# A change to a kernel

A Trainium2 kernel in Tile. Each change is traced through the code before it is run; then its result is given, and at the end why.

## The inputs

From the reference program:

~~~python
D_MODEL = 1024
BATCH = 1
SEQ = 512
DEPTH = 2
HEAD_DIM = 64
N_GROUP_HEADS = 4
GROUP_WIDTH = N_GROUP_HEADS * HEAD_DIM
MIX_WIDTH = 4 * GROUP_WIDTH
MLA_Q_RANK = 256
MLA_KV_RANK = 128
MLA_NOPE = 64
MLA_ROPE = 32
MLA_V = 64
SWA_KV_HEADS = 2
SWA_WINDOW = 128
IDX_HEADS = 8
IDX_DIM = 32
DSA_TOPK = 256
FOX_HEADS = 4
D_FF = 4 * D_MODEL
ROPE_THETA = 10000.0
Q_BLOCK = 128
EPS = 1e-6
IN_SPLITS = (
    MLA_Q_RANK, MLA_KV_RANK, MLA_ROPE,
    GROUP_WIDTH, SWA_KV_HEADS * HEAD_DIM, SWA_KV_HEADS * HEAD_DIM,
    GROUP_WIDTH, GROUP_WIDTH, GROUP_WIDTH, IDX_HEADS * IDX_DIM, IDX_DIM, IDX_HEADS,
    GROUP_WIDTH, GROUP_WIDTH, GROUP_WIDTH, FOX_HEADS,
)
IN_WIDTH = sum(IN_SPLITS)
DEPTH_2 = 1
HEADS_PER_GROUP = 8
ATTN_GROUPS = ((128, 1), (512, 4), (2048, 16))
N_GROUPS = len(ATTN_GROUPS)
N_ATTN_HEADS = N_GROUPS * HEADS_PER_GROUP
ATTN_WIDTH = HEADS_PER_GROUP * HEAD_DIM
QKV_WIDTH = N_GROUPS * 3 * ATTN_WIDTH
BLOCK = 128
POOL_WINDOWS = (2, 4, 8, 16)
def setup_inputs(seed=0):
    out = dict(first_inputs(seed))
    for name, value in second_inputs(seed + 1).items():
        if name != "x":
            out[name + "_2"] = value
    return out
def setup_inputs(seed=0):
    import zlib
    import numpy as np
    out = dict(_drawn_inputs(seed))
    spreads = {}
    factors = {'mla_q_norm': 8.0,
     'mla_kv_norm': 6.039,
     'swa_sinks': 8.0,
     'fox_b_f': 2.867,
     'norm_g_2': 3.683,
     'b_ada_2': 8.0,
     'pool_scale_2': 3.308}
    for name, (base, spread) in spreads.items():
        noise = np.random.default_rng([zlib.crc32(name.encode()), seed]).standard_normal(out[name].shape)
        drawn = base * np.exp(spread * noise) if base else spread * noise
        out[name] = __import__('jax').numpy.asarray(drawn.astype(out[name].dtype))
    for name, factor in factors.items():
        out[name] = (out[name] * factor).astype(out[name].dtype)
    return out
~~~

## The kernel

This version passes the check below. Parts that the changes do not touch are left out, as marked.

~~~python
import math
from contextlib import ExitStack
import numpy as np
import concourse.bass as bass
import concourse.tile as tile
from concourse import mybir
from concourse._compat import with_exitstack
from concourse.masks import make_identity
F32 = mybir.dt.float32
F32R = mybir.dt.float32r
AF = mybir.ActivationFunctionType
ALU = mybir.AluOpType
PSUM = bass.MemoryType.PSUM
DRAM = bass.MemoryType.DRAM
P = 128
S = 512
NB = S // P
D = 1024
KD = D // P
DFF = 4096
HALF = 512
NEG = -1.0e30
TAKEN = -3.0e38
EPS = 1e-6
TOPK = 128
SEGS, MIXES, PBUFS, PTS, VS = 4, 4, 3, 2, 8
QKS, V2S, PB2, B2S, GATES, PT2 = 8, 8, 2, 8, 4, 2
AHEAD, RAWS, HIS, TMPS, HALVES = 2, 3, 4, 3, 4
FIRST = 3
BANKS = {"acc": 2, "tq": 1, "tp": 2, "sc": 2, "pv": 1}
HEADS2 = ((0, 0), (0, 1), (1, 0), (1, 1), (2, 0), (2, 1), (1, 2), (2, 2), (0, 2))
FULL = ((0,), (1, 3), (2,))
BAND = ((0, 2), (1, 3))
A_Q, A_KV, A_KR = 0, 256, 384
B_Q, B_K, B_V = 416, 672, 800
C_Q, C_K, C_V = 928, 1184, 1440
C_I, C_W = 1696, 1984
D_Q, D_K, D_V, D_F = 1992, 2248, 2504, 2760
IN_W = 2764
I_N = D_Q - C_I
QKV2, Z2, U2, ZP2, GA2, GP2 = 0, 4608, 5120, 5632, 6144, 7168
def f(ap):
    return ap.bitcast(F32)
def halves(ap):
    return ap[:, :HALF], ap[:, HALF:]
class Kern:
    def __init__(self, ctx, tc, t):
        self.ctx, self.tc, self.nc, self.t = ctx, tc, tc.nc, t
        self.n = 0
        nc = self.nc
        E = ctx.enter_context
        self.const = E(tc.tile_pool(name="const", bufs=1))
        self.xp = E(tc.tile_pool(name="xp", bufs=1))
        self.hp = E(tc.tile_pool(name="hp", bufs=1))
        self.wp = E(tc.tile_pool(name="wp", bufs=1))
        self.tmp = E(tc.tile_pool(name="tmp", bufs=1))
        self.small = E(tc.tile_pool(name="small", bufs=1))
        self.dram = E(tc.tile_pool(name="dram", bufs=1, space=DRAM))
        self.ps = E(tc.tile_pool(name="ps", bufs=2, space=PSUM))
        c = self.const
        nc.scalar.preload_act_table_set("natural_log_exp_and_others")
        self.ident = c.tile([P, P], F32, tag="ident", name="ident")
        make_identity(nc, self.ident)
        self.nident = c.tile([P, P], F32, tag="nident", name="nident")
        nc.vector.tensor_scalar(self.nident, self.ident, -1.0, None, ALU.mult)
        self.x = self.xp.tile([P, NB, D], F32, tag="x", name="x")
        self.plan, self.sent, self.made, self.used = [], 0, 0, 0
        self.raws, self.prepped = {}, {}
        self.whole = set()
        self.turns = 0
        self.lo_engine = nc.gpsimd
    def load_x(self):
        for b in range(NB):
            self.nc.sync.dma_start(self.x[:, b], self.t["x"][0, b * P : (b + 1) * P, :])
            if b == 0:
                g = self.row(self.t["norm1"][0])
                for _ in range(RAWS):
                    self.send()
        return g
    def name(self, s):
        self.n += 1
        return f"{s}_{self.n}"
    def psum(self, tag, cols=HALF):
        return self.ps.tile([P, cols], F32, tag=tag, name=self.name(tag), bufs=BANKS[tag])
    def scratch(self):
        return self.tmp.tile([P, D], F32, tag="tmp", name=self.name("tmp"), bufs=TMPS)
    def half(self):
        return self.tmp.tile([P, S], F32, tag="t2", name=self.name("t2"), bufs=HALVES)
    def stat(self, cols=16):
        return self.small.tile([P, 32], F32, tag="st", name=self.name("st"), bufs=11)[:, :cols]
    def astat(self):
        return self.small.tile([P, NB], F32, tag="sa", name=self.name("sa"), bufs=16)
    def chunk(self, ap):
        return ap.rearrange("(k p) c -> p k c", p=P)
    def send(self):
        ap = self.plan[self.sent]
        kt, cols = ap.shape[1], ap.shape[2]
        raw = self.wp.tile([P, 1024], F32, tag="raw", name=self.name("raw"), bufs=RAWS)
        v = raw[:, : kt * cols].rearrange("p (k c) -> p k c", k=kt)
        self.nc.sync.dma_start(v, ap)
        self.raws[self.sent] = raw
        self.sent += 1
    def make(self):
        n = self.made
        while self.sent < min(len(self.plan), n + 3):
            self.send()
        ap = self.plan[n]
        self.made += 1
        raw = self.raws.pop(n)
        if n in self.whole:
            self.prepped[n] = raw
            return
        kt, cols = ap.shape[1], ap.shape[2]
        m = kt * cols
        hi = self.wp.tile([P, 1024], F32R, tag="whi", name=self.name("whi"), bufs=HIS)[:, :m]
        lo = self.wp.tile([P, 1024], F32R, tag="wlo", name=self.name("wlo"), bufs=HIS)[:, :m]
        raw = raw[:, :m]
        self.nc.scalar.activation(hi, raw, AF.Copy)
        self.lo_engine.tensor_tensor(lo, raw, f(hi), ALU.subtract)
        sh = lambda a: a.rearrange("p (k c) -> p k c", k=kt)
        self.prepped[n] = (sh(hi), sh(lo))
    def weights(self, count=1):
        while self.made < min(len(self.plan), self.used + count + AHEAD):
            self.make()
        got = [self.prepped.pop(self.used + i) for i in range(count)]
        self.used += count
        return got
    def mm3(self, out, lhsT, rhs, first, last):
        mm = self.nc.tensor.matmul
        mm(out, lhsT[0], rhs[0], start=first, stop=False)
        mm(out, lhsT[0], rhs[1], start=False, stop=False)
        mm(out, lhsT[1], rhs[0], start=False, stop=last)
    def split(self, hi, lo, src, scale=None):
        if scale is None:
            self.nc.scalar.activation(hi, src, AF.Copy)
            self.nc.vector.tensor_tensor(lo, src, f(hi), ALU.subtract)
        else:
            self.nc.scalar.activation(hi, src, AF.Copy, scale=scale)
            self.nc.vector.scalar_tensor_tensor(lo, src, scale, f(hi), ALU.mult, ALU.subtract)
    def token_proj(self, hT, chunks, blk, cols):
        out = self.psum("acc")[:, :cols]
        kts = [(c, k) for c in chunks for k in range(c[0].shape[1])]
        for n, (c, k) in enumerate(kts):
            tok = slice(blk * P, (blk + 1) * P)
            self.mm3(
                out,
                (hT[0][:, n, tok], hT[1][:, n, tok]),
                (c[0][:, k], c[1][:, k]),
                n == 0,
                n == len(kts) - 1,
            )
        return out
    def feature_proj(self, hT, chunk, at, tag="acc"):
        out = self.psum(tag)
        kt = chunk[0].shape[1]
        for k in range(kt):
            self.mm3(
                out,
                (chunk[0][:, k, at : at + P], chunk[1][:, k, at : at + P]),
                (hT[0][:, k], hT[1][:, k]),
                k == 0,
                k == kt - 1,
            )
        return out
    def rstd(self, ss, width):
        v = self.stat(ss.shape[1])
        self.nc.vector.tensor_scalar(v, ss, 1.0 / width, EPS, ALU.mult, ALU.add)
        return self.rsqrt(v)
    def rsqrt(self, v):
        nc = self.nc
        n = v.shape[1]
        y, a = self.stat(n), self.stat(n)
        nc.scalar.activation(a, v, AF.Ln)
        nc.scalar.activation(y, a, AF.Exp, scale=-0.5)
        nc.vector.tensor_tensor(a, y, y, ALU.mult)
        nc.vector.tensor_tensor(a, a, v, ALU.mult)
        nc.vector.tensor_scalar(a, a, -0.5, 1.5, ALU.mult, ALU.add)
        nc.vector.tensor_tensor(y, y, a, ALU.mult)
        return y
    def row(self, ap):
        r = self.scratch()
        self.nc.sync.dma_start(r, ap.partition_broadcast(P))
        return r
    def new_hT(self):
        return (
            self.hp.tile([P, KD, S], F32R, tag="hTh", name=self.name("hTh")),
            self.hp.tile([P, KD, S], F32R, tag="hTl", name=self.name("hTl")),
        )
    def norm_to_hT(self, g):
        nc = self.nc
        hT = self.new_hT()
        for b in range(NB):
            h, ss = self.scratch(), self.stat(1)
            nc.scalar.activation(h, self.x[:, b], AF.Square, accum_out=ss)
            r = self.rstd(ss, D)
            nc.vector.scalar_tensor_tensor(h, self.x[:, b], r, g, ALU.mult, ALU.mult)
            self.turn(hT, h, b)
        return hT
    def turn_bank(self):
        self.turns += 1
        return self.psum(("tp", "tq", "tp")[self.turns % 3])
    def turn(self, hT, h, b):
        for q in range(2):
            pt = self.turn_bank()
            for k in range(4):
                at = (q * 4 + k) * P
                self.nc.tensor.transpose(pt[:, k * P : (k + 1) * P], h[:, at : at + P], self.ident)
            o = [t[:, q * 4 : q * 4 + 4, b * P : (b + 1) * P] for t in hT]
            self.split(o[0], o[1], pt.rearrange("p (k c) -> p k c", k=4))
    def rope(self, dst, src, tab, b):
        nc = self.nc
        H, d = src.shape[1], src.shape[2]
        h = d // 2
        full = tab[:, b, 0:d].unsqueeze(1).to_broadcast([P, H, d])
        lo_s = tab[:, b, d : d + h].unsqueeze(1).to_broadcast([P, H, h])
        hi_s = tab[:, b, d + h : 2 * d].unsqueeze(1).to_broadcast([P, H, h])
        t = self.half()[:, : H * d].rearrange("p (a c) -> p a c", a=H)
        nc.vector.tensor_tensor(dst, src, full, ALU.mult)
        nc.vector.tensor_tensor(t[:, :, 0:h], src[:, :, h:d], lo_s, ALU.mult)
        nc.vector.tensor_tensor(t[:, :, h:d], src[:, :, 0:h], hi_s, ALU.mult)
        nc.gpsimd.tensor_tensor(dst, dst, t, ALU.add)
    def seg(self):
        return tuple(
            self.att.tile([P, 4, S], F32R, tag="seg", name=self.name("seg"), bufs=SEGS) for _ in range(2)
        )
    def new_v(self):
        return tuple(
            self.att.tile([P, NB, P], F32R, tag="v", name=self.name("v"), bufs=self.vbufs) for _ in range(2)
        )
    def put_v(self, v, b, src):
        o = [t[:, b].rearrange("p (h c) -> p h c", c=64) for t in v]
        self.split(o[0], o[1], src)
    def pv(self, out, v, j, th, first, last):
        self.mm3(out, tuple(x[:, j] for x in v), th, first, last)
    def softmax(self, hd):
# ... lines 236 to 241 left out
        pb = self.att.tile([P, 1280], F32, tag="p", name=self.name("p"), bufs=PBUFS)
# ... lines 243 to 273 left out
    def new_pt(self):
        return self.att.tile([P, 2, S], F32R, tag="pt", name=self.name("pt"), bufs=self.pts)
# ... lines 276 to 306 left out
    def mix(self):
        return self.att.tile([P, 2, S], F32R, tag="mix", name=self.name("mix"), bufs=MIXES)
# ... lines 309 to 325 left out
        def tok(a, z, kt):
            for k in range(0, KD, kt):
                plan.append(ch(w_in[k * P : min(k + kt, KD) * P, a:z]))
        def out(br):
            for half in range(2):
                plan.append(
                    ch(t["w_out"][l, br * 256 : (br + 1) * 256, half * HALF : (half + 1) * HALF])
                )
# ... lines 334 to 365 left out
    def consts_first(self):
        nc, c, t = self.nc, self.fc, self.t
        def load(name, shape, src):
            o = c.tile(shape, F32, tag=name, name=name)
            nc.sync.dma_start(o, src)
            return o
# ... lines 372 to 377 left out
        self.ones = c.tile([P, P], F32, tag="ones", name="ones")
        nc.vector.memset(self.ones, 1.0)
    def indexer(self, l, hT):
        nc = self.nc
        chunks = self.weights(3)
        kst = self.att.tile([P, S], F32R, tag="nrow", name=self.name("kst"), bufs=1)
        acc = self.att.tile([P, 256 + 384 + 512], F32, tag="dsa", name=self.name("dsa"), bufs=1)
        self.dsa = [(self.causal[:, 384:512], P)]
        offs = (None, 0, 256, 640)
        def rotate(b):
            pj = self.token_proj(hT, chunks, b, I_N)
            r = self.half()
            rv = r[:, 0:288].rearrange("p (a c) -> p a c", a=9)
            self.rope(rv, pj[:, 0:288].rearrange("p (a c) -> p a c", a=9), self.rope32, b)
            if b:
                nc.scalar.copy(r[:, 288:296], pj[:, 288:296])
            return r
        def score(b, r):
# ... lines 396 to 410 left out
            qst = self.att.tile([P, 8, P], F32R, tag="pt", name=self.name("qst"), bufs=self.pts)
# ... lines 412 to 424 left out
            for h in range(8):
                sc = self.psum("sc")[:, :n]
                nc.tensor.matmul(sc, qst[:, h], kst[:, :n], start=True, stop=True)
                e = self.att.tile([P, S], F32, tag="bias", name=self.name("rel"), bufs=2)[:, :n]
# ... lines 429 to 434 left out
    def lagged(self, first, then):
        last = first(0)
        for b in range(1, NB + 1):
            now = first(b) if b < NB else None
            then(b - 1, last)
            last = now
    def topk(self):
        nc = self.nc
        at = self.tc.cur_priority
        self.tc.cur_priority = at + 20000
        for a, n in self.dsa[1:]:
            for _ in range(TOPK // 8):
                m8 = self.small.tile([P, 8], F32, tag="m8", name=self.name("m8"), bufs=2)
                nc.vector.max(out=m8, in_=a)
                nc.vector.match_replace(out=a, in_to_replace=m8, in_values=a, imm_value=TAKEN)
            nc.vector.tensor_scalar(a, a, -2.0e38, NEG, ALU.is_gt, ALU.mult)
        self.tc.cur_priority = at
# ... lines 452 to 454 left out
        def rotate(b):
            pj = self.token_proj(hT, ch, b, 256)
            r = self.half()[:, :256]
            rv = r.rearrange("p (h c) -> p h c", c=64)
            n = 256 // step
            self.rope(rv[:, ::step], pj[:, :n].rearrange("p (h c) -> p h c", c=64), self.rope64, b)
            if take:
                nc.gpsimd.tensor_copy(rv[:, 1::2], rv[:, ::2])
                take(b, pj[:, n:256])
            return r
        def turn(b, r):
            pt = self.psum("tq")[:, :256]
            for c in range(2):
                nc.tensor.transpose(pt[:, c * P : (c + 1) * P], r[:, c * P : (c + 1) * P], self.ident)
            o = [t[:, at : at + 2, b * P : (b + 1) * P] for t in sg]
            self.split(o[0], o[1], pt.rearrange("p (m c) -> p m c", m=2))
        self.lagged(rotate, turn)
    def layer(self, l, hT):
        self.latent_inputs(l, hT)
        self.indexer(l, hT)
        self.topk()
        self.lat += (self.weights(2),)
        ma = [self.latent_pair(n) for n in range(2)]
        md = self.forgetting(l, hT)
        mc = self.selected(l, hT)
        self.w_out(ma)
        mb = self.window(l, hT)
        for m in (md, mc, mb):
            self.w_out(m)
    def latent_inputs(self, l, hT):
        nc, t = self.nc, self.t
        ch = self.weights(4)
        g = self.att.tile([P, 384], F32, tag="glat", name=self.name("glat"), bufs=1)
# ... lines 488 to 490 left out
        kr = self.att.tile([P, NB, 32], F32, tag="kr", name=self.name("kr"), bufs=1)
# ... lines 492 to 545 left out
        def turn(b, qk):
            pt = self.psum("tq")
            for c in range(4):
                nc.tensor.transpose(pt[0:96, c * P : (c + 1) * P], qk[:, c], self.ident)
            o = [x[0:96, :, b * P : (b + 1) * P] for x in sg]
            self.split(o[0], o[1], pt[0:96].rearrange("p (m c) -> p m c", m=4))
# ... lines 552 to 556 left out
    def two_pairs(self, sg, vs, order, **kw):
        out = []
        for n in range(2):
            heads = []
            for a in range(2):
                rows = slice(a * 64, a * 64 + 64)
                hd = dict(q=tuple(x[rows, n] for x in sg), k=tuple(x[rows, 2 + n] for x in sg))
                hd.update({k: x(2 * n + a) if callable(x) else x for k, x in kw.items()})
                heads.append(hd)
            out.append(self.mixed_pair(heads, vs[n], order))
        return out
    def window(self, l, hT):
        nc, t = self.nc, self.t
        sink = self.att.tile([P, 4], F32, tag="sink", name=self.name("sink"), bufs=1)
# ... lines 571 to 573 left out
        def values(b, src):
            for g in range(2):
                self.put_v(vs[g], b, src[:, g * 64 : g * 64 + 64].unsqueeze(1).to_broadcast([P, 2, 64]))
# ... lines 577 to 583 left out
    def forgetting(self, l, hT):
# ... lines 585 to 592 left out
        bf = self.att.tile([P, 4], F32, tag="bf", name=self.name("bf"), bufs=1)
        nc.sync.dma_start(bf, t["fox_b_f"][l].partition_broadcast(P))
        lf = self.att.tile([P, NB, 4], F32, tag="lf", name=self.name("lf"), bufs=1)
        cum = self.att.tile([P, NB, 4], F32, tag="cum", name=self.name("cum"), bufs=1)
# ... lines 597 to 616 left out
        def spans(hh):
# ... lines 618 to 623 left out
            nrow = self.att.tile([P, S], F32, tag="nrow", name=self.name("nrow"), bufs=1)
            nc.scalar.copy(nrow, pr)
            def bias(i, m):
                o = self.att.tile([P, S], F32, tag="bias", name=self.name("bias"), bufs=2)[:, :m]
                nc.vector.scalar_tensor_tensor(
                    o, nrow[:, :m], cum[:, i, hh : hh + 1], self.causal[:, S - m :], ALU.add, ALU.add
                )
                return o
            return [(0, (i + 1) * P, bias) for i in range(NB)]
        return self.two_pairs(sg, vs, FULL, spans=lambda h: lambda: spans(h), scale=1.0)
    def selected(self, l, hT):
        sg = self.seg()
        self.roped(hT, self.weights(2), sg, 0)
        self.roped(hT, self.weights(2), sg, 2)
        ch = self.weights(2)
        vs = [self.new_v() for _ in range(2)]
        for b in range(NB):
            pj = self.token_proj(hT, ch, b, 256)
            for n in range(2):
                self.put_v(vs[n], b, pj[:, n * P : (n + 1) * P].rearrange("p (h c) -> p h c", c=64))
        return self.two_pairs(sg, vs, FULL, spans=[(0, n, a) for a, n in self.dsa], scale=0.125)
    def first_tiles(self, hT, chunks):
        outs = [self.psum(("acc", "sc")[n // 2]) for n in range(len(chunks))]
        for half in range(2):
            cs = slice(half * 256, (half + 1) * 256)
            for out, c in zip(outs, chunks):
                for k in range(KD):
                    self.mm3(
                        out[:, cs], (c[0][:, k], c[1][:, k]), (hT[0][:, k, cs], hT[1][:, k, cs]),
                        k == 0, k == KD - 1,
                    )
        return outs
    def ffn(self, l):
# ... lines 657 to 659 left out
        for c in range(8):
            acts, ready = [], []
            for n in range(4):
# ... lines 663 to 669 left out
                a = self.fp.tile([P, 2, S], F32R, tag="act", name=self.name("act"), bufs=9)
# ... lines 671 to 678 left out
            def group(b, half, ws):
                out = self.psum(("acc", "sc")[b % 2])
                tok = slice(b * P, (b + 1) * P)
                for n, a in enumerate(acts):
                    w = ws[n // 2]
                    self.mm3(
                        out, (a[:, 0, tok], a[:, 1, tok]), (w[0][:, n % 2], w[1][:, n % 2]), n == 0, n == 3
                    )
                xs = self.x[:, b, half * HALF : (half + 1) * HALF]
                nc.vector.tensor_tensor(xs, out, xs, ALU.add)
# ... lines 689 to 699 left out
    def first(self):
        tc, t = self.tc, self.t
        with ExitStack() as es:
            self.fc = es.enter_context(tc.tile_pool(name="fc", bufs=1))
# ... lines 704 to 706 left out
            for l in range(2):
                with ExitStack() as e2:
                    self.att = e2.enter_context(tc.tile_pool(name=f"att{l}", bufs=1))
                    self.vbufs, self.pts = VS, PTS
                    self.layer(l, hT)
                with ExitStack() as e2:
                    self.fp = e2.enter_context(tc.tile_pool(name=f"ffn{l}", bufs=1))
# ... lines 714 to 720 left out
    def ffn_row(self, ap):
        r = self.fp.tile([P, D], F32, tag="row", name=self.name("row"), bufs=3)
        self.nc.sync.dma_start(r, ap.partition_broadcast(P))
        return r
    def between(self):
        nc, fp = self.nc, self.fp
        rows = [self.ffn_row(r) for r in (self.t["final_norm"], self.mod[1])]
        shift = self.small.tile([P, KD], F32, tag="shift", name="shift")
        nc.sync.dma_start(shift, self.mod[0].rearrange("(k p) -> p k", p=P))
        self.v1 = self.small.tile([P, NB], F32, tag="v1", name="v1")
        hT = self.new_hT()
        for b in range(NB):
            x, h = self.x[:, b], fp.tile([P, D], F32, tag="nh", name=self.name("nh"), bufs=3)
# ... lines 734 to 757 left out
    def modulation(self, part, k):
        nc, t, ap = self.nc, self.t, self.fp
        (w,) = self.weights()
        if part == 0 and k == 0:
            self.mod = self.dram.tile([3, D], F32, tag="mod", name="mod")
            self.cvec = ap.tile([P, KD], F32, tag="cvec", name="cvec")
            nc.sync.dma_start(self.cvec, t["c_2"][0].rearrange("(k p) -> p k", p=P))
            self.ones_r = ap.tile([P, 2], F32R, tag="ones_r", name="ones_r")
            nc.vector.memset(f(self.ones_r), 1.0)
        c = self.cvec[:, k : k + 1]
        if k == 0:
            self.ada = ap.tile([P, D], F32, tag="ada", name=f"ada{part}", bufs=1)
# ... lines 770 to 774 left out
        parts = [ap.tile([P, D], F32R, tag="ada_s", name=f"ada_s{part}_{i}", bufs=2) for i in range(2)]
        self.split(parts[0], parts[1], self.ada)
        row = ap.tile([2, D], F32, tag="ada_row", name=f"ada_row{part}", bufs=1)
        b = ap.tile([2, D], F32, tag="ada_b", name=f"ada_b{part}", bufs=1)
# ... lines 779 to 785 left out
        if part == 1:
            g = ap.tile([2, D], F32, tag="ada_b", name="ada_g", bufs=1)
# ... lines 788 to 790 left out
    def bias_tables(self):
        nc, t = self.nc, self.t
        W = 384 + 256 + 256
        self.bt = self.dram.tile([24, P, 384], F32, tag="bt", name="bt")
        with self.tc.tile_pool(name="bias", bufs=1) as bp:
            rb = bp.tile([33, 24], F32, tag="rb", name="rb")
            nc.vector.memset(rb[32:33], 1.0)
            nc.sync.dma_start(rb[0:32], t["rel_bias_2"])
            oh = bp.tile([33, W], F32, tag="oh", name="oh")
            nc.sync.dma_start(oh, t["c_buckets"])
            tb = bp.tile([24, W], F32, tag="tb", name="tb")
# ... lines 802 to 811 left out
    def bias_tile(self, h):
        o = self.b2()
        at = 0
        for g, n in enumerate((256, 128, 128)):
            base = self.bt[g * 8 + h, 0:1, P - 1 : P]
            src = bass.AP(tensor=base.tensor, offset=base.offset, ap=[[383, P], [1, n]])
            self.nc.sync.dma_start(o[:, at : at + n], src)
            at += n
        return o
# ... lines 821 to 825 left out
        def pair(hp):
            plan.append(cols(Z2 + hp * P))
            for g, which in HEADS2:
                plan.append(cols(QKV2 + g * 1536 + which * 512 + hp * P))
# ... lines 830 to 851 left out
    def sigmoid(self, dst, src):
        nc = self.nc
        nc.scalar.activation(dst, src, AF.Exp, scale=-1.0)
        nc.vector.tensor_scalar(dst, dst, 1.0, None, ALU.add)
        nc.vector.reciprocal(dst, dst)
    def b2(self):
        return self.att.tile([P, S], F32, tag="b2", name=self.name("b2"), bufs=B2S)
    def new_qk(self):
        return self.att.tile([P, 2, S], F32R, tag="qk", name=self.name("qk"), bufs=QKS)
    def silu(self, src):
        o, e = self.b2(), self.b2()
        self.nc.scalar.copy(o, src)
        self.sigmoid(e, o)
        self.nc.vector.tensor_tensor(o, o, e, ALU.mult)
        return o
# ... lines 867 to 871 left out
        def proj():
            if ready:
                return ready.pop(0)
            (c,) = self.weights()
            return self.feature_proj(hT, c, 0)
# ... lines 877 to 896 left out
    def pair_attention(self, hp, sz, qk, vs):
        nc = self.nc
        st = self.att.tile([P, NB, 4], F32, tag="st0", name=self.name("st0"), bufs=2)
        st1 = self.att.tile([P, 2, 2, 2, NB], F32, tag="st1", name=self.name("st1"), bufs=2)
        bias = [self.bias_tile(2 * hp + a) for a in range(2)]
        pbs = [self.att.tile([P, 1920], F32, tag="p", name=self.name("p"), bufs=PB2) for _ in range(2)]
# ... lines 903 to 935 left out
        dr = self.dram.tile([S, 4], F32, tag="x0", name=self.name("x0"), bufs=2)
        nc.sync.dma_start(dr.rearrange("(b p) k -> p b k", p=P), st)
        sp = self.att.tile([P, NB, 2, 2], F32, tag="sp", name=self.name("sp"), bufs=2)
        nc.sync.dma_start(sp, dr.rearrange("(l c) (a k) -> l c a k", c=4, a=2))
        ms = self.att.tile([P, 3, 2, NB], F32, tag="ms", name=self.name("ms"), bufs=2)
        m0 = sp[:, :, :, 0].rearrange("p c a -> p a c")
        d0 = sp[:, :, :, 1].rearrange("p c a -> p a c")
        M, den, w = (
            self.att.tile([P, 2, NB], F32, tag=k, name=self.name(k), bufs=2) for k in ("M", "den", "wd")
# ... lines 945 to 958 left out
        dr = self.dram.tile([S, 2], F32, tag="x1", name=self.name("x1"), bufs=2)
        f0p = self.att.tile([P, NB, 2], F32, tag="f0p", name=self.name("f0p"), bufs=2)
        nc.vector.tensor_copy(f0p, ms[:, 0].rearrange("p a c -> p c a"))
        nc.sync.dma_start(dr.rearrange("(l c) a -> l c a", c=4), f0p)
        f0 = self.att.tile([P, NB, 2], F32, tag="f0", name=self.name("f0"), bufs=2)
# ... lines 964 to 1008 left out
    def pool_inputs(self, g, hT):
# ... lines 1010 to 1023 left out
        pl = self.tmp.tile([P, 2, S], F32R, tag="tmp", name=self.name("pl"), bufs=TMPS)
# ... lines 1025 to 1027 left out
    def pool_mix(self, g, pl, sz):
        (w,) = self.weights()
        o = self.psum("acc")
        self.mm3(o, (w[0][:, 0], w[1][:, 0]), (pl[:, 0], pl[:, 1]), True, True)
        self.nc.vector.scalar_tensor_tensor(sz, o, self.psc[:, g : g + 1], sz, ALU.mult, ALU.mult)
        self.split(self.azp[0][:, g], self.azp[1][:, g], sz)
    def gates(self, n, hT):
        both = (self.b2(), self.b2()) if n % 2 else halves(self.scratch())
        (c,) = self.weights()
        p, a = both
        self.sigmoid(p, self.feature_proj(hT, c, 0))
        (c,) = self.weights()
        self.nc.vector.tensor_tensor(p, self.feature_proj(self.azp, c, 0), p, ALU.mult)
        (c,) = self.weights()
        self.sigmoid(a, self.feature_proj(hT, c, 0))
        return p, a
    def second(self, hT):
        nc, t, tc = self.nc, self.t, self.tc
        xs = self.dram.tile([S, D], F32, tag="xs", name="xs")
        for b in range(NB):
            nc.sync.dma_start(xs[b * P : (b + 1) * P, :], self.x[:, b])
        aza = self.xp.tile([P, 2, 4, S], F32R, tag="x", name="aza")
        self.aza = (aza[:, 0], aza[:, 1])
        with tc.tile_pool(name="att2", bufs=1) as self.att:
            self.vbufs, self.pts = V2S, PT2
            azp = self.att.tile([P, 2, 4, S], F32R, tag="azp", name="azp")
            self.azp = (azp[:, 0], azp[:, 1])
            self.psc = self.att.tile([P, 4], F32, tag="psc", name="psc")
            nc.sync.dma_start(self.psc, t["pool_scale_2"][0].rearrange("(g p) -> p g", p=P))
            self.short = self.att.tile([P, 4, 16], F32, tag="short", name="short")
# ... lines 1058 to 1082 left out
            xb = self.hp.tile([P, NB, D], F32, tag="hTh", name="xb")
            rows = self.hp.tile([P, 4, D], F32, tag="hTl", name="rows")
# ... lines 1085 to 1089 left out
            ss = self.att.tile([P, NB, 2], F32, tag="ss", name="ss")
# ... lines 1091 to 1121 left out
def tile_two_blocks(ctx: ExitStack, tc: tile.TileContext, **t: bass.AP):
    k = Kern(ctx, tc, t)
    for l in range(2):
        k.plan += k.plan_layer(l)
    k.plan += k.plan_second()
    k.second(k.first())
def _rope_table(d):
    half = d // 2
    inv = np.float32(1.0) / (
        np.float32(10000.0) ** (np.arange(0, half, dtype=np.float32) * np.float32(2.0) / np.float32(d))
    )
    ang = np.arange(S, dtype=np.float32)[:, None] * inv[None, :].astype(np.float32)
    c, s = np.cos(ang).astype(np.float32), np.sin(ang).astype(np.float32)
    return np.ascontiguousarray(np.concatenate([c, c, -s, s], axis=1))
def _bucket(n):
    exact = 16
    nf = np.maximum(n, 1).astype(np.float32)
    large = exact + (
        np.log(nf / np.float32(exact)) / np.float32(math.log(2048 / exact)) * np.float32(16)
    ).astype(np.int32)
    return np.where(n < exact, n, np.minimum(large, 31))
# ... lines 1143 to 1163 left out
_INS = [
# ... lines 1165 to 1168 left out
def kernel(**inputs):
# ... lines 1170 to 1175 left out
    for name, a in given.items():
        arrays[f"in_{name}_dram"] = a
        args[name] = nc.dram_tensor(
            f"in_{name}_dram", a.shape, mybir.dt.from_np(a.dtype), kind="ExternalInput"
        ).ap()
    args["out"] = nc.dram_tensor("out_0_dram", (1, S, D), F32, kind="ExternalOutput").ap()
# ... lines 1182 to 1186 left out
~~~

## The check

Each version is built for the chip and then run in the instruction-level simulator with its race detector on. The run must end, and the outputs must be finite and agree with the reference within bounds. A version can fail by a data race, a semaphore race, a deadlock, NaN or inf, wrong values, a read of memory that it has not written, or a refusal by the build. The simulator fills memory that was never written with NaN and refuses most reads of bytes that still belong to an earlier tile. Tile gives a tile its slot at its first write; tiles of one tag take their slots in the order in which the code first writes them, while other ready work may be reordered; a deadlock over slots is found when the kernel is built.

## Change 1, to the kernel above

~~~diff
--- before.py
+++ after.py
@@ -23,7 +23,7 @@
 TAKEN = -3.0e38
 EPS = 1e-6
 TOPK = 128
-SEGS, MIXES, PBUFS, PTS, VS = 4, 4, 3, 2, 8
+SEGS, MIXES, PBUFS, PTS, VS = 4, 4, 2, 3, 8
 QKS, V2S, PB2, B2S, GATES, PT2 = 8, 8, 2, 8, 4, 2
 AHEAD, RAWS, HIS, TMPS, HALVES = 2, 3, 4, 3, 4
 FIRST = 3
~~~

### Trace

1. The diff has one hunk, the line `SEGS, MIXES, PBUFS, PTS, VS = 4, 4, 2, 3, 8`. PBUFS goes from 3 to 2, and sets the slots of tag "p" in `softmax`. PTS goes from 2 to 3, and is copied to `self.pts`, the slots of tag "pt" in `new_pt` and of `qst` in `indexer`. SEGS, MIXES and VS keep their values. No shape, PSUM bank, index or named semaphore is edited.

2. Reach of the names. `first` has `self.vbufs, self.pts = VS, PTS` inside the loop over two layers, so pools att0 and att1 change. `second` sets `self.vbufs, self.pts = V2S, PT2`, and `pair_attention` uses `bufs=PB2` with its own [P, 1920] tile. The second block is therefore untouched.

3. Space. One "p" tile is 1280 * 4 = 5120 bytes per partition. One "pt" tile is 2 * 512 * 4 = 4096 bytes, and `qst` of [P, 8, P] is 8 * 128 * 4 = 4096 too, so the tag's maximum stays 4096. Before: 3 * 5120 + 2 * 4096 = 23552. After: 2 * 5120 + 3 * 4096 = 22528. Each layer's pool shrinks by 1024 bytes, so an out-of-space refusal does not follow.

4. Are two "p" slots enough for what is live at once? `softmax(self, hd)` takes one head and allocates one `pb`. `two_pairs` builds `heads` with `for a in range(2)` and calls `mixed_pair(heads, vs[n], order)` once per pair. The order in which `mixed_pair` writes and reads its `pb` tiles is left out. From the printed structure a pair has two heads, each with a 1280-column tile: spans 128 + 256 + 384 + 512 = 1280, the whole score triangle of one head. Two heads fill exactly two slots.

5. Slot walk for "p". Pair 0: head 0 takes slot 0 and head 1 slot 1. Pair 1: head 0 first writes slot 0 again, and must wait until pair 0's readers of that tile have finished. With three slots it would have taken slot 2 at once. Those readers belong to the previous `mixed_pair` call, earlier in code order, so the wait points backwards. In a middle trip, from `latent_pair(1)` to `forgetting`, and in the last, the second pair of `window`, the same holds provided each call consumes its own tiles. A printed value such as `ma` carries mixes of tag "mix" with MIXES slots, not "p" tiles.

6. Can the delayed `topk` close a cycle with the scarcer slots? It is issued with `self.tc.cur_priority = at + 20000`, and `selected` uses its result through `spans=[(0, n, a) for a, n in self.dsa]`. The "p" tiles of `selected` come after those of `forgetting` and before those of `window`. `topk` touches `a` in the "dsa" tile and `m8`; it takes no "p" or "pt" slot. So a `selected` tile may hold a "p" slot while waiting for `topk`, but `topk` never waits for that slot. The result is delay, with no loop.

7. The one-slot "nrow" tile: `kst` uses it in `indexer`, and `forgetting` takes one per head in `spans`. Could head 1's `nrow` wait on something that needs a third "p"? It waits for head 0's `bias` reads, which feed head 0's scores. Head 0 has its own slot, so those proceed. "bias" has two slots, and its readers are also earlier in order.

8. The third "pt" slot. `qst` in `score` and the later `new_pt` tiles rotate over 0, 1, 2 in place of 0, 1. Apart from the space they take (step 3), extra slots relax the waits for this tag's slots. Could a fresh slot expose unwritten bytes that an older tile used to cover? Matmul reads of bytes still belonging to an earlier tile are refused in the passing version, so for the "pt" tiles, which matmuls read, reuse cannot have supplied them; each "pt" tile's own writes must cover its reads whichever slot it gets. The matmul reading `qst[:, h]` met a fresh slot on its first tile already.

9. Ordering. Tile tracks write and read history per tile and generates the semaphores, so a changed rotation gets new release waits without any hand-written wait to adjust. The printed lines contain no manual semaphore and no address arithmetic on these tags. PSUM tags keep `BANKS`, so the bank count and the accumulation groups stay as they are.

10. Values. Slot counts enter no arithmetic: `pb` and `pt` keep their shapes and dtypes, and no operand of an instruction changes engine or memory.

11. Weighing. The riskiest new access is the third head's first write of "p", now into slot 0 behind the previous pair's readers. It is closed by `for a in range(2)` with one `mixed_pair` per pair, which makes two live tiles the apparent need. What remains open is the left-out body of `mixed_pair` and `latent_pair`, where holding a third tile would deadlock at build. The forecast is that the version passes, with slightly less overlap on "p" and more on "pt".

Verdict before the run: it passes the check (chance of passing: 88 in 100).

### Result

The version passed the check.

## Why change 1 passed

A near version was refused by the build:

~~~text
ValueError: Not enough space for pool "att0" with 103.6875 kb per partition, max_allocated=0 in MemoryType.SB. There was 100.84375 kb per partition left
  Pool allocated at kernel.py:709
  line 1183, in kernel: tile_two_blocks(tc, **args)
~~~

From that version to this one:

~~~diff
--- before.py
+++ after.py
@@ -24,5 +24,5 @@
 EPS = 1e-6
 TOPK = 128
-SEGS, MIXES, PBUFS, PTS, VS = 4, 4, 3, 3, 8
+SEGS, MIXES, PBUFS, PTS, VS = 4, 4, 2, 3, 8
 QKS, V2S, PB2, B2S, GATES, PT2 = 8, 8, 2, 8, 4, 2
 AHEAD, RAWS, HIS, TMPS, HALVES = 2, 3, 4, 3, 4
~~~

Two things could have broken: space and the reuse of "p" slots. Space is the tight one. A "p" tile is 1280 * 4 = 5120 bytes (5 KiB) per partition and a "pt" tile 2 * 512 * 4 = 4096 bytes (4 KiB). The near version, with PBUFS 3 and PTS 3, asked 103.6875 KiB for "att0" with 100.84375 KiB left, 2.84375 KiB too much.

The near version and this one differ in that one constant line. Cutting PBUFS to 2 takes 5 KiB off, so by arithmetic "att0" needs 98.6875 KiB and 2.15625 KiB stays free. The version before the change works out at 99.6875 KiB. The smaller PBUFS therefore pays for the third "pt" slot; the message gives the limit and the code gives the sizes.

In this kernel, with two "p" slots, a new tile waits until the tile two earlier is released. `two_pairs` builds two heads (`for a in range(2)`) and passes both to one `mixed_pair` call, so two live tiles appear to be enough. The body of `mixed_pair` is left out. The passing build shows that no slot cycle arises, and Tile generates the release waits.

On a chip. No chip run of this version is shown, and a pass in the simulator leaves that open.

The trace in hindsight. The forecast was right. Step 3 decided the space question: 23552 bytes before and 22528 after, 1024 less, the same 1 KiB that separates the two totals worked out above from the message and the tile sizes (99.6875 KiB against 98.6875 KiB). It rested on the change alone and did not form the pool's total; the near version's message supplies that. Steps 4, 5 and 11 rested on the left-out body of `mixed_pair` and, for the latent heads, `latent_pair`. The result settles that doubt: two "p" slots do not deadlock at build.

To carry over. When one tag's `bufs` rises and another's falls in the same pool, compute the net bytes per partition from each tag's largest tile, and then check that the reduced tag still has a slot for every tile live at once.
